# A change to a kernel

A Trainium2 kernel in raw Bass for eight cores. Each change is traced through the code before it is run; then its result is given, and at the end why.

## The inputs

From the reference program:

~~~python
D_MODEL = 1024
BATCH = 8
SEQ = 2048
DEPTH = 2
P_DIM = 256
N_GROUPS = 4
GROUP_WIDTH = D_MODEL // N_GROUPS
HEAD_DIM = 64
N_HEADS = GROUP_WIDTH // HEAD_DIM
DIFF_QK_DIM = HEAD_DIM // 2
MOBA_BLOCK = 256
MOBA_TOPK = 3
Q_BLOCK = 128
GMLP_CHUNK = 128
CONV_WIDTH = 31
FFN_CONV_WIDTH = 3
D_FF = 256 * ((8 * D_MODEL // 3 + 255) // 256)
ROPE_THETA = 10000.0
EPS = 1e-6
def setup_inputs(seed: int = 0) -> dict:
    key = jax.random.key(seed)
    ks = iter(list(jax.random.split(key, 48)))
    L, D, GW = DEPTH, D_MODEL, GROUP_WIDTH
    def nrm(shape, scale):
        return scale * jax.random.normal(next(ks), shape, jnp.float32)
    def gain(shape):
        return 1.0 + nrm(shape, 0.02)
    offsets = jax.random.randint(next(ks), (BATCH, 1), 0, 1024, dtype=jnp.int32)
    positions = offsets + jnp.arange(SEQ, dtype=jnp.int32)[None, :]
    gmlp_bs = 1.0 + nrm((L, N_HEADS, GMLP_CHUNK), 0.01)
    return {
        "x": nrm((BATCH, SEQ, D), 1.0),
        "p": nrm((L, BATCH, SEQ, P_DIM), 1.0),
        "positions": positions,
        "pre_mix_norm": gain((L, D)),
        "w_in": nrm((L, D, 10 * GW), D ** -0.5),
        "gmlp_ln_g": gain((L, GW)),
        "gmlp_ln_b": nrm((L, GW), 0.02),
        "gmlp_ws": nrm((L, N_HEADS, GMLP_CHUNK, GMLP_CHUNK), GMLP_CHUNK ** -0.5),
        "gmlp_bs": gmlp_bs,
        "conv_dw_w": nrm((L, CONV_WIDTH, GW), CONV_WIDTH ** -0.5),
        "conv_dw_b": nrm((L, GW), 0.02),
        "conv_ln_g": gain((L, GW)),
        "conv_ln_b": nrm((L, GW), 0.02),
        "conv_pw_w": nrm((L, GW, GW), GW ** -0.5),
        "conv_pw_b": nrm((L, GW), 0.02),
        "diff_lq1": nrm((L, DIFF_QK_DIM), 0.1),
        "diff_lk1": nrm((L, DIFF_QK_DIM), 0.1),
        "diff_lq2": nrm((L, DIFF_QK_DIM), 0.1),
        "diff_lk2": nrm((L, DIFF_QK_DIM), 0.1),
        "diff_subln_g": gain((L, HEAD_DIM)),
        "out_norm_a": gain((L, GW)),
        "out_norm_b": gain((L, GW)),
        "out_norm_c": gain((L, GW)),
        "w_out": nrm((L, N_GROUPS * GW, D), (N_GROUPS * GW) ** -0.5),
        "post_mix_norm": gain((L, D)),
        "pre_ffn_norm": gain((L, D)),
        "w_up": nrm((L, D, 2 * D_FF), D ** -0.5),
        "ffn_conv_w": nrm((L, FFN_CONV_WIDTH, 2 * D_FF), FFN_CONV_WIDTH ** -0.5),
        "ffn_conv_b": nrm((L, 2 * D_FF), 0.02),
        "w_down": nrm((L, D_FF, D), D_FF ** -0.5),
        "post_ffn_norm": gain((L, D)),
        "pe_gate_norm": gain((L, D)),
        "w_pe_gate": nrm((L, D, D), D ** -0.5),
        "w_pe_proj": nrm((L, P_DIM, D), P_DIM ** -0.5),
    }
~~~

## The kernel

This version passes the check below. Parts that the changes do not touch are left out, as marked.

~~~python
import math
import numpy as np
from contextlib import ExitStack
import concourse.bass as bass
import concourse.mybir as mybir
from concourse.bass_utils import run_bass_kernel_spmd
F32 = mybir.dt.float32
BF16 = mybir.dt.bfloat16
I32 = mybir.dt.int32
AF = mybir.ActivationFunctionType
ALU = mybir.AluOpType
AX = mybir.AxisListType
L = 2
D = 1024
SEQ = 2048
GW = 256
DFF = 2816
NJ = DFF // 128
NT = 4
TW = 512
MASK = 30000.0
BIGG = 1.0e6
EPS = 1e-6
class Sig:
    def __init__(self, sem, known):
        self.sem = sem
        self.n = 0
        self.known = known
        self.seen = {}
    def tick(self, *key):
        self.n += 1
        self.seen[key] = self.n
        return self.sem, 1
    def tick16(self, *key):
        self.n += 16
        self.seen[key] = self.n
        return self.sem, 16
    def at(self, *key):
        if self.known is None:
            return self.sem, 1
        return self.sem, self.known[key]
class Banks:
    def __init__(self, banks):
        self.banks = banks
        self.i = 0
        self.home = {}
        self.freed = [None] * len(banks)
    def take(self, key, freed_by):
        b = self.i % len(self.banks)
        self.i += 1
        self.home[key] = self.banks[b]
        before, self.freed[b] = self.freed[b], freed_by
        return self.banks[b], before
    def of(self, *key):
        return self.home[key]
# ... lines 56 to 61 left out
    def rotT(block):
        h = block // 2
        m = np.zeros((128, 128), np.float32)
        for b0 in range(0, 128, block):
            for i in range(h):
                m[b0 + i + h, b0 + i] = -1.0
                m[b0 + i, b0 + i + h] = 1.0
        return m
# ... lines 70 to 82 left out
    cf = np.concatenate([tril, pmask, invf64[:, None], invf32[:, None], gmask], axis=1).astype(np.float32)
    ind = (-MASK) * (np.arange(SEQ)[None, :] // 256 == np.arange(8)[:, None]).astype(np.float32)
    return np.ascontiguousarray(cmat), np.ascontiguousarray(cf), np.ascontiguousarray(ind)
def _fm(v, c):
    return np.ascontiguousarray(np.asarray(v, np.float32).reshape(c, 128).T)
def _host_params(inp):
# ... lines 89 to 100 left out
    for l in range(L):
        for cc in range(2):
            for hh in range(2):
                gb[l, cc, hh * 64:(hh + 1) * 64, :] = np.tile(bs[l, 2 * cc + hh], 4)[None, :]
    wsT = np.ascontiguousarray(np.asarray(inp["gmlp_ws"], np.float32).transpose(0, 1, 3, 2))
    return np.ascontiguousarray(pv.astype(np.float32)), np.ascontiguousarray(glnb), gb, wsT
PV_OFF = {}
def _pv_layout():
    o = 0
    for name, n in (("vd", L * 5 * 8), ("vg", L * 7 * 2), ("wdw", L * 2 * 31), ("fcw", L * 44 * 3), ("fcb", L * 44), ("gsub", L), ("lamv", L * 4 * 32)):
        PV_OFF[name] = o
        o += n
    return o
PV_N = _pv_layout()
def build(known=None):
    nc = bass.Bass("TRN2", target_bir_lowering=False)
    def din(name, shape, dt=F32):
        return nc.dram_tensor(name, list(shape), dt, kind="ExternalInput").ap()
# ... lines 119 to 135 left out
    out_d = nc.dram_tensor("outT", [D, SEQ], F32, kind="ExternalOutput").ap()
    wup_s = nc.dram_tensor("wup_s", [L, NJ, 128, 8 * 2 * 128], BF16, kind="Internal").ap()
    wdn_s = nc.dram_tensor("wdn_s", [L, 8, 128, NJ * 128], BF16, kind="Internal").ap()
    es = ExitStack()
    sigs = {}
    with es:
        def sig(name):
            s = Sig(es.enter_context(nc.semaphore(name)), None if known is None else known[name])
            sigs[name] = s
            return s
        def tile_(stack, name, cols, dt=F32):
            return stack.enter_context(nc.sbuf_tensor(name, [128, cols], dt))[:, :]
        xT = tile_(es, "xT_sb", 8 * SEQ).rearrange("p (c s) -> p c s", c=8)
        hT = tile_(es, "hT_sb", 8 * SEQ, BF16).rearrange("p (c s) -> p c s", c=8)
        cmat = tile_(es, "cmat_sb", 768, BF16)
        IDENT, ONES, BLK2, R64, R32, TRI = [cmat[:, i * 128:(i + 1) * 128] for i in range(6)]
        cf = tile_(es, "cf_sb", 262)
        TRIL = cf[:, 0:128]
        PMASK = cf[:, 128:256].rearrange("p (q n) -> p q n", n=8)
        INVF = [cf[:, 256:257], cf[:, 257:258]]
        GMASK = cf[:, 258:262]
        pv = tile_(es, "pv_sb", PV_N)
        def PVv(name, n):
            return pv[:, PV_OFF[name]:PV_OFF[name] + n]
        vd = PVv("vd", L * 5 * 8).rearrange("p (l v c) -> p l v c", l=L, v=5)
        vg = PVv("vg", L * 7 * 2).rearrange("p (l v c) -> p l v c", l=L, v=7)
        wdw = PVv("wdw", L * 2 * 31).rearrange("p (l c k) -> p l c k", l=L, c=2)
        fcw = PVv("fcw", L * 44 * 3).rearrange("p (l j k) -> p l j k", l=L, j=44)
        fcb = PVv("fcb", L * 44).rearrange("p (l j) -> p l j", l=L)
        gsub = PVv("gsub", L)
        lamv = PVv("lamv", L * 4 * 32).rearrange("p (l v k) -> p l v k", l=L, v=4)
        lnv = tile_(es, "lnv", 512)
        rstd = tile_(es, "rstd", 512)
# ... lines 169 to 175 left out
        ph = ExitStack()
# ... lines 177 to 181 left out
        ph = ExitStack()
# ... lines 183 to 185 left out
        PA = [tile_(ph, "PA%d" % i, 512, BF16) for i in range(4)]
# ... lines 187 to 194 left out
        kmb = tile_(ph, "kmb", 16, BF16)
        ph.close()
        ph = ExitStack()
        Kd = tile_(ph, "Kd", SEQ, BF16)
        vaugD = tile_(ph, "vaugD", 16 * 2 * 128, BF16).rearrange("p (s h d) -> p s h d", s=16, h=2)
        Qd = [tile_(ph, "Qd%d" % i, 512, BF16) for i in range(NT)]
        PD = [tile_(ph, "PD%d" % i, 512, BF16) for i in range(4)]
        zbD = [tile_(ph, "zbD%d" % i, 512, BF16) for i in range(2)]
        t1D = tile_(ph, "t1D", 512)
        t2D = tile_(ph, "t2D", 512)
        rdenD = tile_(ph, "rdenD", 512)
        ods = [tile_(ph, "ods%d" % i, 512) for i in range(2)]
        Qm = [[tile_(ph, "Qm%d_%d" % (i, g), 512, BF16) for g in range(4)] for i in range(2)]
        ph.close()
        ph = ExitStack()
        uT = tile_(ph, "uT", 2 * SEQ, BF16).rearrange("p (c s) -> p c s", c=2)
        vgl = tile_(ph, "vgl", 16 * 256, BF16).rearrange("p (n d) -> p n d", n=16)
        glnb = tile_(ph, "glnb_sb", 512).rearrange("p (v d) -> p v d", v=2)
        gb = tile_(ph, "gb_sb", 1024).rearrange("p (c s) -> p c s", c=2)
        wsf = tile_(ph, "wsf", 512).rearrange("p (h i) -> p h i", h=4)
        wsb = tile_(ph, "wsb", 512, BF16).rearrange("p (h i) -> p h i", h=4)
        stats = tile_(ph, "stats", 16 * 6)
        mv = tile_(ph, "mv", 32).rearrange("p (n k) -> p n k", k=2)
        rsd = tile_(ph, "rsd", 16)
        vtmp = tile_(ph, "vtmp", 256)
# ... lines 220 to 222 left out
        ph = ExitStack()
# ... lines 224 to 233 left out
        ph = ExitStack()
# ... lines 235 to 237 left out
        ph = ExitStack()
# ... lines 239 to 247 left out
        ph = ExitStack()
# ... lines 249 to 254 left out
        psb = [es.enter_context(nc.psum_tensor("ps%d" % i, [128, 512], F32))[:, :] for i in range(8)]
        A = Banks(psb[0:4])
        B = Banks(psb[4:8])
# ... lines 258 to 260 left out
        ld_up = [sig("ld_up%d" % i) for i in range(3)]
        ld_dn = [sig("ld_dn%d" % i) for i in range(3)]
        ld_pe = sig("ld_pe")
        ld_wg = [sig("ld_wg%d" % i) for i in range(4)]
        precast = sig("precast")
        st_out = sig("st_out")
        nstat, proj, rot, vps, gps, tps, score, pvm = [sig(n) for n in ("pe_nstat", "pe_proj", "pe_rot", "pe_vps", "pe_gate", "pe_tps", "pe_score", "pe_pv")]
        dconv, mmix, outp, upp, dnp, pgate, pemb, pwm = [sig(n) for n in ("pe_dconv", "pe_mmix", "pe_out", "pe_up", "pe_down", "pe_pgate", "pe_pemb", "pe_pw")]
        nsq, nln, nrs, zcp, vcp, qbc, ex, fin = [sig(n) for n in ("act_nsq", "act_nln", "act_nrs", "act_zcp", "act_vcp", "act_qbias", "act_exp", "act_fin")]
        tabs, lame, gel, ln2, sgm, cyc, sil_, pwc = [sig(n) for n in ("act_sin", "act_lam", "act_gelu", "act_ln2", "act_sig", "act_conv", "act_silu", "act_pw")]
        ycp_a, ucp, utap, hsave, ggl, psg = [sig(n) for n in ("act_ycp", "act_ucp", "act_utap", "act_halo", "act_ffgelu", "act_psig")]
        nout, rtab, qk1, qk2, qkr, kmean, gate, bst = [sig(n) for n in ("dve_nout", "dve_rtab", "dve_qk1", "dve_qk2", "dve_qkr", "dve_kmean", "dve_gate", "dve_bst")]
        msets, ofin, lamd, odd, qms, wsm, bnst, vlt, vlo, smx = [sig(n) for n in ("dve_set", "dve_ofin", "dve_lam", "dve_od", "dve_qm", "dve_ws", "dve_bn", "dve_vlt", "dve_vln", "dve_smix")]
        dia, glu, cst, ynm, ycp_v, xad, hcp, tp1, tp0, fmul, pmul, padd = [sig(n) for n in ("dve_diag", "dve_glu", "dve_cstat", "dve_yn", "dve_ycp", "dve_xadd", "dve_hcp", "dve_tap1", "dve_tap0", "dve_fmul", "dve_pmul", "dve_padd")]
        def sl(t):
            return slice(t * TW, (t + 1) * TW)
        SQ, SQ_BEFORE, RS_BEFORE = {}, {}, {}
        squares, scaled = [], []
        def plan_norm(key, C, last_use):
            for c in range(C):
                SQ[key, c] = sq[len(squares) % 3]
                if len(squares) >= 3:
                    SQ_BEFORE[key, c] = squares[-3]
                squares.append((key, c))
            if scaled:
                RS_BEFORE[key] = scaled[-1]
            scaled.append((key, last_use))
# ... lines 288 to 309 left out
        def done_norm0(l):
            return nout.at(("x", l, 0, 3), 7)
        def done_moba(l):
            return nout.at(("a", l, 3), 1)
        def done_diff(l):
            return nout.at(("d", l, 1, 3), 0)
        def done_gmlp(l):
            return nout.at(("b", l, 3), 1)
        def done_conv(l):
            return nout.at(("c", l, 3), 1)
        def done_out(l):
            return xad.at("o", l, 3, 7)
        def done_ffn(l):
            return xad.at("f", l, 3, 7)
        def done_gate(l):
            return padd.at(l, 7, 3)
        WORDER = (0, 1, 2, 7, 8, 9, 3, 4, 5, 6)
        NB_IN = len(WORDER)
        NB_ALL = NB_IN + 4 * NT
        DSCALE = 32.0 ** -0.5
        def wblock(i):
            return ws[i % 4]
        def loaded(l, i):
            return ld_ws[i % 4].at(l, i)
        def pe_norm(e, key, C, lhs):
            bank, before = B.take(key, (nrs, key))
            if before is not None:
                e.wait_ge(*before[0].at(*before[1:]))
            for c in range(C):
                e.wait_ge(*nsq.at(key, c))
                e.matmul(bank, lhsT=lhs, rhs=SQ[key, c], start=c == 0, stop=c == C - 1).then_inc(*nstat.tick(key, c))
        def pe_take(e, banks, key, freed_by):
            bank, before = banks.take(key, freed_by)
            if before is not None:
                e.wait_ge(*before[0].at(*before[1:]))
            return bank
        def pe_proj(e, key, w, cs, t, freed_by):
            bank = pe_take(e, A, key, freed_by)
            for kc in range(7):
                e.matmul(bank, lhsT=w[:, kc, cs], rhs=hT[:, kc, sl(t)], start=kc == 0, stop=False)
            e.matmul(bank, lhsT=w[:, 7, cs], rhs=hT[:, 7, sl(t)], start=False, stop=True).then_inc(*proj.tick(*key))
        def pe_rope(e, key, RM, zb):
            bank = pe_take(e, A, ("rot",) + key, (qk2,) + key)
            e.wait_ge(*zcp.at(*key))
            e.matmul(bank, lhsT=RM, rhs=zb, start=True, stop=True).then_inc(*rot.tick(*key))
        def pe_vproj(e, grp, l, c, w):
            cs = slice(c * 128, (c + 1) * 128)
            for g in range(4):
                bank = pe_take(e, A, ("v", grp, l, c, g), (vcp, grp, l, c, g))
                for s4 in range(4):
                    s = g * 4 + s4
                    for kc in range(8):
                        i = e.matmul(bank[:, s4 * 128:(s4 + 1) * 128], lhsT=hT[:, kc, s * 128:(s + 1) * 128], rhs=w[:, kc, cs], start=kc == 0, stop=kc == 7)
                i.then_inc(*vps.tick(grp, l, c, g))
        def zb_slot(zbs, c, kind, t):
            return zbs[(c * 8 + (4 if kind == "q" else 0) + t) % 2]
        def pe_moba(e, l):
            e.wait_ge(*tabs.at(l, 0, "C"))
            wq, wk, wv = wblock(0), wblock(1), wblock(2)
            for c in range(2):
# ... lines 370 to 378 left out
                for qt in range(NT):
# ... lines 380 to 382 left out
                    for hh in range(2):
                        bank = pe_take(e, A, ("g", l, c, qt, hh), (gate, l, c, qt, hh))
                        e.wait_ge(*qkr.at(*key, hh))
                        for j in range(4):
                            i = e.matmul(bank[:, j * 8:(j + 1) * 8], lhsT=Qa[qt][hh][0:64, j * 128:(j + 1) * 128], rhs=kmb[0:64, hh * 8:(hh + 1) * 8], start=True, stop=True)
# ... lines 388 to 393 left out
                for qt in range(NT):
                    for hh in range(2):
                        O = pe_take(e, B, ("O", "a", l, c, qt, hh), (ofin, "a", l, c, qt, hh))
# ... lines 397 to 399 left out
                        for kt in range(nk + 2):
                            if kt < nk:
# ... lines 402 to 405 left out
                                if jd >= 0:
                                    i = e.matmul(bank[:, c0:c0 + 128], lhsT=IDENT, rhs=TRI, start=False, stop=True)
                                i.then_inc(*score.tick("a", l, c, qt, hh, kt))
                            if kt >= 2:
                                k2 = kt - 2
                                c0 = max(0, 128 * (k2 - 4 * qt))
                                e.wait_ge(*ex.at("a", l, c, qt, hh, k2))
                                e.matmul(O[:, c0:512], lhsT=vaugA[:, k2, hh, :], rhs=PA[p_slot("a", c, qt, hh, k2)][:, c0:512], start=k2 == 0, stop=k2 == nk - 1).then_inc(*pvm.tick("a", l, c, qt, hh, k2))
            for t in range(NT):
                pe_norm(e, ("a", l, t), 2, ONES)
        P_AT, P_BEFORE = {}, {}
# ... lines 417 to 428 left out
        def p_slot(grp, *name):
            return P_AT[(grp,) + name]
        def pe_diff(e, l):
            e.wait_ge(*tabs.at(l, 1, "C"))
            wq, wk, wv = wblock(3), wblock(4), wblock(5)
            for c in range(2):
# ... lines 435 to 439 left out
                    pe_rope(e, key, R32, zb_slot(zbD, c, "k", t))
                e.wait_ge(*loaded(l, 5))
                pe_vproj(e, "d", l, c, wv)
                e.wait_ge(*loaded(l, 3))
                for qt in range(NT):
                    key = ("d", l, c, "q", qt)
                    pe_proj(e, key, wq, cs, qt, (zcp,) + key)
                    pe_rope(e, key, R32, zb_slot(zbD, c, "q", qt))
                for qt in range(NT):
                    for hh in range(2):
                        O = [pe_take(e, B, ("O", "d", l, c, qt, hh, m), (ofin, "d", l, c, qt, hh, m)) for m in range(2)]
                        nk = 4 * qt + 4
                        e.wait_ge(*qms.at(l, c, qt, 3))
                        for kt in range(nk + 1):
                            for m in range(2):
                                if kt < nk:
                                    jd = kt - 4 * qt
                                    c0 = max(0, 128 * jd)
                                    bank = pe_take(e, A, ("s", "d", l, c, qt, hh, kt, m), (ex, "d", l, c, qt, hh, kt, m))
                                    i = e.matmul(bank[:, c0:512], lhsT=Kd[:, kt * 128:(kt + 1) * 128], rhs=Qm[qt % 2][hh * 2 + m][:, c0:512], start=True, stop=jd < 0)
                                    if jd >= 0:
                                        i = e.matmul(bank[:, c0:c0 + 128], lhsT=IDENT, rhs=TRI, start=False, stop=True)
                                    i.then_inc(*score.tick("d", l, c, qt, hh, kt, m))
                            for m in range(2):
                                if kt >= 1:
                                    k2 = kt - 1
                                    c0 = max(0, 128 * (k2 - 4 * qt))
                                    e.wait_ge(*ex.at("d", l, c, qt, hh, k2, m))
                                    e.matmul(O[m][:, c0:512], lhsT=vaugD[:, k2, hh, :], rhs=PD[p_slot("d", c, qt, hh, k2, m)][:, c0:512], start=k2 == 0, stop=k2 == nk - 1).then_inc(*pvm.tick("d", l, c, qt, hh, k2, m))
                        if hh == 0 and qt > 0:
                            pe_norm(e, ("d", l, c, qt - 1), 1, BLK2)
                pe_norm(e, ("d", l, c, NT - 1), 1, BLK2)
        def pe_gmlp(e, l):
# ... lines 473 to 486 left out
            for t in range(NT):
                pss = [pe_take(e, A, ("mm", l, t, cc), (smx, l, t, cc, 0)) for cc in range(2)]
                for s4 in range(4):
                    n = t * 4 + s4
                    e.wait_ge(*vlo.at(l, n))
                    for cc in range(2):
                        for hh in range(2):
# ... lines 494 to 533 left out
        def ycp(dc):
            return ycp_a if dc % 2 == 0 else ycp_v
# ... lines 536 to 604 left out
        def act_norm(e, key, C, src, ready, n_feat, eps=EPS):
            for c in range(C):
                if ready is not None:
                    e.wait_ge(*ready(c))
                if (key, c) in SQ_BEFORE:
                    e.wait_ge(*nstat.at(*SQ_BEFORE[key, c]))
                e.activation(out=SQ[key, c], in_=src(c), func=AF.Square).then_inc(*nsq.tick(key, c))
            act_rstd(e, key, nstat.at(key, C - 1), B.of(*key), 1.0 / n_feat, eps)
        def act_rstd(e, key, ready, src, scale, eps):
            e.wait_ge(*ready)
            if key in RS_BEFORE:
                e.wait_ge(*nrs.at(RS_BEFORE[key][0]))
            e.activation(out=lnv, in_=src, func=AF.Ln, scale=scale, bias=eps).then_inc(*nln.tick(key))
            e.wait_ge(*nln.at(key))
            if key in RS_BEFORE:
                use = RS_BEFORE[key][1]
                e.wait_ge(*use[0].at(*use[1:]))
            e.activation(out=rstd, in_=lnv, func=AF.Exp, scale=-0.5).then_inc(*nrs.tick(key))
        def act_zcopy(e, key, zb, before):
            e.wait_ge(*proj.at(*key))
            if before is not None:
                e.wait_ge(*rot.at(*before))
                e.wait_ge(*qk1.at(*before))
            e.activation(out=zb, in_=A.of(*key), func=AF.Copy).then_inc(*zcp.tick(*key))
        def zb_before(grp, l, c, kind, t):
            n = c * 8 + (4 if kind == "q" else 0) + t - 2
            if n < 0:
                return None
            return (grp, l, n // 8, "q" if n % 8 >= 4 else "k", n % 4)
        def act_vcopy(e, grp, l, c, vaug):
            for g in range(4):
                e.wait_ge(*vps.at(grp, l, c, g))
                if c > 0:
                    e.wait_ge(*pvm.at(*last_pv(grp, l, c - 1)))
                else:
                    e.wait_ge(*msets.at(grp, l))
                e.activation(out=vaug[:, g * 4:(g + 1) * 4, :, 0:64], in_=A.of("v", grp, l, c, g).rearrange("p (s h d) -> p s h d", s=4, h=2), func=AF.Copy).then_inc(*vcp.tick(grp, l, c, g))
        def last_pv(grp, l, c):
            return (grp, l, c, NT - 1, 1, 4 * NT - 1) + ((1,) if grp == "d" else ())
        def act_recip(e, O, ready, rden, before, name):
            e.wait_ge(*ready)
            if before is not None:
                e.wait_ge(*before)
            e.activation(out=rden[0:64, :], in_=O[64:128, :], func=AF.Ln).then_inc(*fin.tick(*name, "ln"))
            e.wait_ge(*fin.at(*name, "ln"))
            e.activation(out=rden[0:64, :], in_=rden[0:64, :], func=AF.Exp, scale=-1.0).then_inc(*fin.tick(*name, "exp"))
        def act_tables(e, l, which):
            for tab, dst in (("S", ropeS), ("C", ropeC)):
                e.wait_ge(*rtab.at(l, which, tab))
                e.activation(out=dst, in_=ropev, func=AF.Sin, scale=2 * math.pi * (1 - 1e-6)).then_inc(*tabs.tick(l, which, tab))
# ... lines 655 to 756 left out
        def act_ycopies(e, grp, l, t, yt, ready, bank):
            for dc in range(0, 8, 2):
                e.wait_ge(*ready(dc))
                if t > 0:
                    e.wait_ge(*xad.at(grp, l, t - 1, dc))
                e.activation(out=yt[:, dc, :], in_=bank(dc), func=AF.Copy).then_inc(*ycp_a.tick(grp, l, t, dc))
        def act_out(e, l):
            e.wait_ge(*done_conv(l))
            for t in range(NT):
                act_ycopies(e, "o", l, t, yt_o, lambda dc: outp.at(l, t, dc), lambda dc: B_or_A("o", l, t, dc))
                act_norm(e, ("o", l, t), 8, lambda c: yt_o[:, c, :], lambda c: ycp(c).at("o", l, t, c), D)
        def B_or_A(*key):
            return A.of(*key) if key in A.home else B.of(*key)
# ... lines 770 to 795 left out
        def act_gelu(e, l, t, j):
            e.wait_ge(*tp0.at(l, t, j, 0))
            e.activation(out=cvo[j % 2][0], in_=cvo[j % 2][0], func=AF.Gelu_apprx_tanh).then_inc(*ggl.tick(l, t, j))
        def act_gate(e, l):
            e.wait_ge(*done_ffn(l))
            for t in range(NT):
                act_norm(e, ("x", l, 4, t), 8, lambda c: xT[:, c, sl(t)], None, D)
            for dc in range(8):
                for t in range(NT):
                    n = dc * NT + t
                    e.wait_ge(*pgate.at(l, dc, t))
                    if n >= 2:
                        e.wait_ge(*pmul.at(l, *divmod(n - 2, NT)))
                    e.activation(out=sgt[n % 2], in_=A.of("pg", l, dc, t), func=AF.Sigmoid).then_inc(*psg.tick(l, dc, t))
# ... lines 810 to 826 left out
        def dve_norm(e, key, C, src, dst, gain):
            e.wait_ge(*nrs.at(key))
            for c in range(C):
                e.scalar_tensor_tensor(out=dst(c), in0=src(c), scalar=gain(c), in1=rstd, op0=ALU.mult, op1=ALU.mult).then_inc(*nout.tick(key, c))
        def dve_tables(e, l, which):
            e.wait_ge(*ld_pos.at(l, which))
            for tab, shift in (("S", 0.0), ("C", 0.25)):
                if tab == "C":
                    e.wait_ge(*tabs.at(l, which, "S"))
                e.tensor_scalar(out=ropev, in0=posi, scalar1=INVF[which], scalar2=shift, op0=ALU.mult, op1=ALU.add).then_inc(*rtab.tick(l, which, tab, 0))
                e.wait_ge(*rtab.at(l, which, tab, 0))
                e.tensor_copy(out=ropek, in_=ropev).then_inc(*rtab.tick(l, which, tab, 1))
                e.wait_ge(*rtab.at(l, which, tab, 1))
                e.tensor_tensor(out=ropev, in0=ropev, in1=ropek, op=ALU.subtract).then_inc(*rtab.tick(l, which, tab))
        def dve_rope12(e, key, zb, t, t1, t2):
            e.wait_ge(*zcp.at(*key))
            if (("r",) + key) in ROPE_BEFORE:
                e.wait_ge(*qkr.at(*ROPE_BEFORE[("r",) + key]))
            e.tensor_tensor(out=t1, in0=zb, in1=ropeC[:, sl(t)], op=ALU.mult).then_inc(*qk1.tick(*key))
            e.wait_ge(*rot.at(*key))
            e.tensor_tensor(out=t2, in0=A.of("rot", *key), in1=ropeS[:, sl(t)], op=ALU.mult).then_inc(*qk2.tick(*key))
            e.wait_ge(*qk2.at(*key))
        ROPE_BEFORE = {}
# ... lines 850 to 854 left out
        def dve_moba(e, l):
            e.wait_ge(*tabs.at(l, 0, "C"))
            e.memset(vaugA[:, :, :, 64:128], 1.0).then_inc(*msets.tick("a", l))
            e.memset(bstg4, 0.0).then_inc(*msets.tick("b", l))
            for c in range(2):
                for t in range(NT):
                    key = ("a", l, c, "k", t)
                    dve_rope12(e, key, zb_slot(zbA, c, "k", t), t, t1A, t2A)
                    for hh in range(2):
                        if c > 0 and t == 0:
                            e.wait_ge(*score.at("a", l, 0, NT - 1, hh, 4 * NT - 1))
                        e.tensor_tensor(out=Kaug[hh][0:64, sl(t)], in0=t1A[hh * 64:(hh + 1) * 64, :], in1=t2A[hh * 64:(hh + 1) * 64, :], op=ALU.add).then_inc(*qkr.tick(*key, hh))
                for hh in range(2):
                    e.wait_ge(*qkr.at("a", l, c, "k", NT - 1, hh))
                    if c > 0:
                        e.wait_ge(*gps.at(l, c - 1, NT - 1, hh))
                    e.tensor_reduce(out=kmf[0:64, hh * 8:(hh + 1) * 8], in_=Kaug[hh][0:64, :].rearrange("p (n k) -> p n k", k=256), axis=AX.X, op=ALU.add).then_inc(*kmean.tick(l, c, hh, 0))
                    e.wait_ge(*kmean.at(l, c, hh, 0))
                    e.tensor_scalar(out=kmb[0:64, hh * 8:(hh + 1) * 8], in0=kmf[0:64, hh * 8:(hh + 1) * 8], scalar1=1.0 / 256, scalar2=None, op0=ALU.mult).then_inc(*kmean.tick(l, c, hh, 1))
                for qt in range(NT):
                    key = ("a", l, c, "q", qt)
                    dve_rope12(e, key, zb_slot(zbA, c, "q", qt), qt, t1A, t2A)
                    for hh in range(2):
                        if c > 0:
                            e.wait_ge(*score.at("a", l, c - 1, qt, hh, 4 * qt + 3))
                        e.tensor_tensor(out=Qa[qt][hh][0:64, :], in0=t1A[hh * 64:(hh + 1) * 64, :], in1=t2A[hh * 64:(hh + 1) * 64, :], op=ALU.add).then_inc(*qkr.tick(*key, hh))
                    for hh in range(2):
                        name = (l, c, qt, hh)
# ... lines 883 to 900 left out
                for qt in range(NT):
                    for hh in range(2):
                        name = ("a", l, c, qt, hh)
                        e.wait_ge(*fin.at(*name, "exp"))
                        e.tensor_tensor(out=catT[hh * 64:(hh + 1) * 64, c, sl(qt)], in0=B.of("O", *name)[0:64, :], in1=rdenA[0:64, :], op=ALU.mult).then_inc(*ofin.tick(*name))
            for t in range(NT):
                dve_norm(e, ("a", l, t), 2, lambda c: catT[:, c, sl(t)], lambda c: catT[:, c, sl(t)], lambda c: vg[:, l, 4, c:c + 1])
        def dve_lambda(e, l):
            lam_init = 0.8 - 0.6 * math.exp(-0.3 * l)
            e.tensor_tensor(out=prod[:, 0:32], in0=lamv[:, l, 0, :], in1=lamv[:, l, 1, :], op=ALU.mult).then_inc(*lamd.tick(l, "p0"))
            e.tensor_tensor(out=prod[:, 32:64], in0=lamv[:, l, 2, :], in1=lamv[:, l, 3, :], op=ALU.mult).then_inc(*lamd.tick(l, "p1"))
            e.wait_ge(*lamd.at(l, "p1"))
            e.tensor_reduce(out=lt[:, 0:2], in_=prod.rearrange("p (n k) -> p n k", k=32), axis=AX.X, op=ALU.add).then_inc(*lamd.tick(l, "sum"))
            e.wait_ge(*lame.at(l))
            e.tensor_tensor(out=lt[:, 4:5], in0=lt[:, 3:4], in1=lt[:, 2:3], op=ALU.subtract).then_inc(*lamd.tick(l, "dif"))
            e.wait_ge(*lamd.at(l, "dif"))
            e.tensor_scalar(out=lt[:, 5:6], in0=lt[:, 4:5], scalar1=-lam_init, scalar2=None, op0=ALU.add).then_inc(*lamd.tick(l, "neg"))
            e.tensor_scalar(out=lt[:, 6:7], in0=gsub[:, l:l + 1], scalar1=1.0 - lam_init, scalar2=None, op0=ALU.mult).then_inc(*lamd.tick(l, "gs"))
        def dve_qmask(e, l, c, qt):
            for g in range(4):
                if qt >= 2:
                    e.wait_ge(*score.at("d", l, c, qt - 2, 1, 4 * (qt - 2) + 3, 1))
                elif c > 0:
                    e.wait_ge(*score.at("d", l, c - 1, qt + 2, 1, 4 * (qt + 2) + 3, 1))
                e.tensor_scalar(out=Qm[qt % 2][g], in0=Qd[qt], scalar1=GMASK[:, g:g + 1], scalar2=None, op0=ALU.mult).then_inc(*qms.tick(l, c, qt, g))
        def dve_diff(e, l):
            e.wait_ge(*tabs.at(l, 1, "C"))
            dve_lambda(e, l)
            e.wait_ge(*lamd.at(l, "gs"))
            e.memset(vaugD[:, :, :, 64:128], 1.0).then_inc(*msets.tick("d", l))
            for c in range(2):
                for t in range(NT):
                    key = ("d", l, c, "k", t)
                    dve_rope12(e, key, zb_slot(zbD, c, "k", t), t, t1D, t2D)
                    if c > 0 and t == 0:
                        e.wait_ge(*score.at("d", l, 0, NT - 1, 1, 4 * NT - 1, 1))
                        e.wait_ge(*odd.at(l, 0, NT - 1, 1))
                    e.tensor_tensor(out=Kd[:, sl(t)], in0=t1D, in1=t2D, op=ALU.add).then_inc(*qkr.tick(*key, 0))
                for qt in range(NT):
                    key = ("d", l, c, "q", qt)
                    dve_rope12(e, key, zb_slot(zbD, c, "q", qt), qt, t1D, t2D)
                    if c > 0:
                        e.wait_ge(*qms.at(l, c - 1, qt, 3))
                    e.tensor_tensor(out=Qd[qt], in0=t1D, in1=t2D, op=ALU.add).then_inc(*qkr.tick(*key, 0))
                e.wait_ge(*qkr.at("d", l, c, "q", NT - 1, 0))
                dve_qmask(e, l, c, 0)
                for qt in range(NT):
                    for hh in range(2):
                        hs = slice(hh * 64, (hh + 1) * 64)
                        if (qt, hh) != (0, 0):
                            e.wait_ge(*odd.at(l, c, *((qt, 0) if hh else (qt - 1, 1))))
                        for m, tt in ((0, t1D), (1, t2D)):
                            name = ("d", l, c, qt, hh, m)
                            e.wait_ge(*fin.at(*name, "exp"))
                            e.tensor_tensor(out=tt[0:64, :], in0=B.of("O", *name)[0:64, :], in1=rdenD[0:64, :], op=ALU.mult).then_inc(*ofin.tick(*name))
                        e.wait_ge(*ofin.at("d", l, c, qt, hh, 1))
                        if qt >= 2:
                            e.wait_ge(*nout.at(("d", l, c, qt - 2), 0))
                        elif c > 0:
                            e.wait_ge(*nout.at(("d", l, c - 1, qt + 2), 0))
                        e.scalar_tensor_tensor(out=ods[qt % 2][hs, :], in0=t2D[0:64, :], scalar=lt[0:64, 5:6], in1=t1D[0:64, :], op0=ALU.mult, op1=ALU.add).then_inc(*odd.tick(l, c, qt, hh))
                        if hh == 0 and qt > 0:
                            dve_norm(e, ("d", l, c, qt - 1), 1, lambda _: ods[(qt - 1) % 2], lambda _: catT[:, 6 + c, sl(qt - 1)], lambda _: lt[:, 6:7])
                        if hh == 0 and qt + 1 < NT:
                            dve_qmask(e, l, c, qt + 1)
                dve_norm(e, ("d", l, c, NT - 1), 1, lambda _: ods[(NT - 1) % 2], lambda _: catT[:, 6 + c, sl(NT - 1)], lambda _: lt[:, 6:7])
        def dve_gmlp(e, l):
            e.wait_ge(*done_diff(l))
            e.wait_ge(*ld_g.at(l))
            for h in range(4):
                e.tensor_tensor(out=wsb[:, h, :], in0=wsf[:, h, :], in1=TRIL, op=ALU.mult).then_inc(*wsm.tick(l, h))
            for n in range(16):
                e.wait_ge(*gel.at("v", l, n // 2))
                e.bn_stats(out=stats[:, n * 6:(n + 1) * 6], in_=vgl[:, n, :]).then_inc(*bnst.tick(l, n, "stats"))
                e.wait_ge(*bnst.at(l, n, "stats"))
                e.bn_aggr(out=mv[:, n, :], in_=stats[:, n * 6:(n + 1) * 6]).then_inc(*bnst.tick(l, n, "aggr"))
            e.wait_ge(*ln2.at(l, "exp"))
            for t in range(NT):
                for s4 in range(4):
                    n = t * 4 + s4
                    if n > 0:
                        e.wait_ge(*vlo.at(l, n - 1))
                    e.tensor_scalar(out=vtmp, in0=vgl[:, n, :], scalar1=mv[:, n, 0:1], scalar2=rsd[:, n:n + 1], op0=ALU.subtract, op1=ALU.mult).then_inc(*vlt.tick(l, n, 0))
                    e.wait_ge(*vlt.at(l, n, 0))
                    e.tensor_tensor(out=vtmp, in0=vtmp, in1=glnb[:, 0, :], op=ALU.mult).then_inc(*vlt.tick(l, n, 1))
                    e.wait_ge(*vlt.at(l, n, 1))
                    if n >= 2:
                        e.wait_ge(*mmix.at(l, n - 2))
                    e.tensor_tensor(out=vln[n % 2], in0=vtmp, in1=glnb[:, 1, :], op=ALU.add).then_inc(*vlo.tick(l, n))
                for cc in range(2):
                    e.wait_ge(*mmix.at(l, 4 * t + 3))
                    if t > 0 or cc > 0:
                        e.wait_ge(*smx.at(l, *((t, 0) if cc else (t - 1, 1)), 1))
                    e.tensor_tensor(out=stmp, in0=A.of("mm", l, t, cc), in1=gb[:, cc, :], op=ALU.add).then_inc(*smx.tick(l, t, cc, 0))
                    e.wait_ge(*smx.at(l, t, cc, 0))
                    e.wait_ge(*gel.at("u", l, t, cc))
                    e.tensor_tensor(out=catT[:, 2 + cc, sl(t)], in0=stmp, in1=uT[:, cc, sl(t)], op=ALU.mult).then_inc(*smx.tick(l, t, cc, 1))
            for t in range(NT):
                dve_norm(e, ("b", l, t), 2, lambda c: catT[:, 2 + c, sl(t)], lambda c: catT[:, 2 + c, sl(t)], lambda c: vg[:, l, 5, c:c + 1])
        def dve_conv(e, l):
            e.wait_ge(*done_gmlp(l))
            e.memset(ybuf[:, 0:32], 0.0).then_inc(*dia.tick(l, "pad"))
            for cc in range(2):
                if cc > 0:
                    e.wait_ge(*dconv.at(l, 0, NT - 1))
                for k in range(31):
                    e.tensor_scalar(out=diag[:, k, :], in0=IDENT, scalar1=wdw[:, l, cc, k:k + 1], scalar2=None, op0=ALU.mult).then_inc(*dia.tick(l, cc, k))
                for t in range(NT):
                    e.wait_ge(*sgm.at(l, cc, t))
                    e.wait_ge(*proj.at("ca", l, cc, t))
                    e.tensor_tensor(out=ybuf[:, 32 + t * TW:32 + (t + 1) * TW], in0=A.of("ca", l, cc, t), in1=sg, op=ALU.mult).then_inc(*glu.tick(l, cc, t))
            for t in range(NT):
                key = ("ln", l, t)
                e.wait_ge(*nstat.at(("ln1", l, t), 1))
                if t > 0:
                    e.wait_ge(*ynm.at(l, t - 1, 1))
                e.tensor_scalar(out=mstat, in0=B.of("ln1", l, t), scalar1=1.0 / GW, scalar2=None, op0=ALU.mult).then_inc(*cst.tick(l, t, 0))
                e.wait_ge(*cst.at(l, t, 0))
                if t > 0:
                    e.wait_ge(*nln.at(("ln", l, t - 1)))
                e.tensor_tensor(out=m2, in0=mstat, in1=mstat, op=ALU.mult).then_inc(*cst.tick(l, t, 1))
                e.wait_ge(*cst.at(l, t, 1))
                e.wait_ge(*nstat.at(key, 1))
                e.scalar_tensor_tensor(out=m2, in0=B.of("ln2", l, t), scalar=1.0 / GW, in1=m2, op0=ALU.mult, op1=ALU.subtract).then_inc(*cst.tick(l, t, 2))
                e.wait_ge(*nrs.at(key))
                for cc in range(2):
                    if t > 0 or cc > 0:
                        e.wait_ge(*sil_.at(l, *((t, 0) if cc else (t - 1, 1))))
                    e.tensor_tensor(out=yn, in0=cy[:, cc, sl(t)], in1=mstat, op=ALU.subtract).then_inc(*cst.tick(l, t, 3 + cc))
                    e.wait_ge(*cst.at(l, t, 3 + cc))
                    e.tensor_tensor(out=yn, in0=yn, in1=rstd, op=ALU.mult).then_inc(*ynm.tick(l, t, cc))
            for t in range(NT):
                dve_norm(e, ("c", l, t), 2, lambda c: catT[:, 4 + c, sl(t)], lambda c: catT[:, 4 + c, sl(t)], lambda c: vg[:, l, 6, c:c + 1])
        def dve_post(e, grp, l, t, yt, vi, ready, bank):
            for dc in range(1, 8, 2):
                e.wait_ge(*ready(dc))
                if t > 0:
                    e.wait_ge(*xad.at(grp, l, t - 1, dc))
                e.tensor_copy(out=yt[:, dc, :], in_=bank(dc)).then_inc(*ycp_v.tick(grp, l, t, dc))
            dve_norm(e, (grp, l, t), 8, lambda c: yt[:, c, :], lambda c: yt[:, c, :], lambda c: vd[:, l, vi, c:c + 1])
            for dc in range(8):
                e.wait_ge(*nout.at((grp, l, t), dc))
                e.tensor_tensor(out=xT[:, dc, sl(t)], in0=xT[:, dc, sl(t)], in1=yt[:, dc, :], op=ALU.add).then_inc(*xad.tick(grp, l, t, dc))
        def dve_out(e, l):
            e.wait_ge(*done_conv(l))
            for t in range(NT):
                dve_post(e, "o", l, t, yt_o, 1, lambda dc: outp.at(l, t, dc), lambda dc: A.of("o", l, t, dc))
        def dve_ffn(e, l):
# ... lines 1049 to 1054 left out
            for t in range(NT):
                for j in range(NJ):
                    n = t * NJ + j
                    s = j % 2
                    for gi in range(2):
# ... lines 1060 to 1066 left out
                        e.wait_ge(*utap.at(l, t, j, gi))
                        e.scalar_tensor_tensor(out=tap[s][gi], in0=ub[s][gi][:, 1:513], scalar=fcw[:, l, jj, 1:2], in1=tap[s][gi], op0=ALU.mult, op1=ALU.add).then_inc(*tp1.tick(l, t, j, gi))
                        e.wait_ge(*tp1.at(l, t, j, gi))
                        if n >= 2:
                            e.wait_ge(*fmul.at(l, *divmod(n - 2, NJ)))
                        e.scalar_tensor_tensor(out=cvo[s][gi], in0=ub[s][gi][:, 0:512], scalar=fcw[:, l, jj, 0:1], in1=tap[s][gi], op0=ALU.mult, op1=ALU.add).then_inc(*tp0.tick(l, t, j, gi))
                    if held is not None:
                        dve_fmul(e, l, *held)
# ... lines 1075 to 1078 left out
        def dve_fmul(e, l, t, j):
            e.wait_ge(*ggl.at(l, t, j))
            e.wait_ge(*tp0.at(l, t, j, 1))
            if t > 0:
                e.wait_ge(*dnp.at(l, t - 1, 7))
            e.tensor_tensor(out=fT[:, j, :], in0=cvo[j % 2][0], in1=cvo[j % 2][1], op=ALU.mult).then_inc(*fmul.tick(l, t, j))
        def dve_gate(e, l):
            e.wait_ge(*done_ffn(l))
# ... lines 1087 to 1131 left out
        def pool_block(e, l, i):
            if i >= 4:
                e.wait_ge(*freed_block(l, i - 4))
            if i < NB_IN:
                src = w_in_d[l].rearrange("(k p) n -> p k n", p=128)[:, :, WORDER[i] * 256:(WORDER[i] + 1) * 256]
            else:
                db = (i - NB_IN) % 4
                src = w_out_d[l].rearrange("(k p) n -> p k n", p=128)[:, :, db * 256:(db + 1) * 256]
            e.dma_start(out=wblock(i), in_=src).then_inc(*ld_ws[i % 4].tick16(l, i))
# ... lines 1141 to 1199 left out
        def sp_up(e, l, n):
            if n >= 3:
                e.wait_ge(*upp.at(l, *divmod(n - 3, NJ), 1))
            e.dma_start(out=wups[n % 3].rearrange("p k g n -> p (k g n)"), in_=wup_s[l, n % NJ]).then_inc(*ld_up[n % 3].tick16(l, n))
        def sp_down(e, l, n):
            if n >= 3:
                e.wait_ge(*dnp.at(l, *divmod(n - 3, 8)))
            e.dma_start(out=wdns[n % 3].rearrange("p j n -> p (j n)"), in_=wdn_s[l, n % 8]).then_inc(*ld_dn[n % 3].tick16(l, n))
# ... lines 1208 to 1214 left out
_CACHE = {}
def _prep_inputs(inp):
    cmat, cf, ind = _host_consts()
# ... lines 1218 to 1232 left out
def kernel(**inputs):
    if "nc" not in _CACHE:
        _CACHE["nc"] = build(build()[1])[0]
    nc = _CACHE["nc"]
    maps = _prep_inputs(inputs)
    res = run_bass_kernel_spmd(nc, maps, core_ids=list(range(8)))
    out = np.stack([np.asarray(r["outT"], np.float32).T for r in res.results], axis=0)
    return np.ascontiguousarray(out)
~~~

## The check

Each version is built for the chip and then run in the instruction-level simulator with its race detector on. The run must end, and the outputs must be finite and agree with the reference within bounds. A version can fail by a data race, a semaphore race, a deadlock, NaN or inf, wrong values, a read of memory that it has not written, or a refusal by the build. The simulator fills memory that was never written with NaN and refuses most reads of bytes that still belong to an earlier tile.

## Change 1, to the kernel above

~~~diff
--- before.py
+++ after.py
@@ -153,7 +153,6 @@
         TRIL = cf[:, 0:128]
         PMASK = cf[:, 128:256].rearrange("p (q n) -> p q n", n=8)
         INVF = [cf[:, 256:257], cf[:, 257:258]]
-        GMASK = cf[:, 258:262]
         pv = tile_(es, "pv_sb", PV_N)
         def PVv(name, n):
             return pv[:, PV_OFF[name]:PV_OFF[name] + n]
@@ -204,7 +203,6 @@
         t2D = tile_(ph, "t2D", 512)
         rdenD = tile_(ph, "rdenD", 512)
         ods = [tile_(ph, "ods%d" % i, 512) for i in range(2)]
-        Qm = [[tile_(ph, "Qm%d_%d" % (i, g), 512, BF16) for g in range(4)] for i in range(2)]
         ph.close()
         ph = ExitStack()
         uT = tile_(ph, "uT", 2 * SEQ, BF16).rearrange("p (c s) -> p c s", c=2)
@@ -270,7 +268,7 @@
         tabs, lame, gel, ln2, sgm, cyc, sil_, pwc = [sig(n) for n in ("act_sin", "act_lam", "act_gelu", "act_ln2", "act_sig", "act_conv", "act_silu", "act_pw")]
         ycp_a, ucp, utap, hsave, ggl, psg = [sig(n) for n in ("act_ycp", "act_ucp", "act_utap", "act_halo", "act_ffgelu", "act_psig")]
         nout, rtab, qk1, qk2, qkr, kmean, gate, bst = [sig(n) for n in ("dve_nout", "dve_rtab", "dve_qk1", "dve_qk2", "dve_qkr", "dve_kmean", "dve_gate", "dve_bst")]
-        msets, ofin, lamd, odd, qms, wsm, bnst, vlt, vlo, smx = [sig(n) for n in ("dve_set", "dve_ofin", "dve_lam", "dve_od", "dve_qm", "dve_ws", "dve_bn", "dve_vlt", "dve_vln", "dve_smix")]
+        msets, ofin, lamd, odd, wsm, bnst, vlt, vlo, smx = [sig(n) for n in ("dve_set", "dve_ofin", "dve_lam", "dve_od", "dve_ws", "dve_bn", "dve_vlt", "dve_vln", "dve_smix")]
         dia, glu, cst, ynm, ycp_v, xad, hcp, tp1, tp0, fmul, pmul, padd = [sig(n) for n in ("dve_diag", "dve_glu", "dve_cstat", "dve_yn", "dve_ycp", "dve_xadd", "dve_hcp", "dve_tap1", "dve_tap0", "dve_fmul", "dve_pmul", "dve_padd")]
         def sl(t):
             return slice(t * TW, (t + 1) * TW)
@@ -449,14 +447,15 @@
                     for hh in range(2):
                         O = [pe_take(e, B, ("O", "d", l, c, qt, hh, m), (ofin, "d", l, c, qt, hh, m)) for m in range(2)]
                         nk = 4 * qt + 4
-                        e.wait_ge(*qms.at(l, c, qt, 3))
+                        e.wait_ge(*qkr.at("d", l, c, "q", qt, 0))
                         for kt in range(nk + 1):
                             for m in range(2):
                                 if kt < nk:
                                     jd = kt - 4 * qt
                                     c0 = max(0, 128 * jd)
                                     bank = pe_take(e, A, ("s", "d", l, c, qt, hh, kt, m), (ex, "d", l, c, qt, hh, kt, m))
-                                    i = e.matmul(bank[:, c0:512], lhsT=Kd[:, kt * 128:(kt + 1) * 128], rhs=Qm[qt % 2][hh * 2 + m][:, c0:512], start=True, stop=jd < 0)
+                                    g = slice(hh * 64 + m * 32, hh * 64 + m * 32 + 32)
+                                    i = e.matmul(bank[:, c0:512], lhsT=Kd[g, kt * 128:(kt + 1) * 128], rhs=Qd[qt][g, c0:512], start=True, stop=jd < 0, tile_position=(hh * 64 + m * 32, 0))
                                     if jd >= 0:
                                         i = e.matmul(bank[:, c0:c0 + 128], lhsT=IDENT, rhs=TRI, start=False, stop=True)
                                     i.then_inc(*score.tick("d", l, c, qt, hh, kt, m))
@@ -916,13 +915,6 @@
             e.wait_ge(*lamd.at(l, "dif"))
             e.tensor_scalar(out=lt[:, 5:6], in0=lt[:, 4:5], scalar1=-lam_init, scalar2=None, op0=ALU.add).then_inc(*lamd.tick(l, "neg"))
             e.tensor_scalar(out=lt[:, 6:7], in0=gsub[:, l:l + 1], scalar1=1.0 - lam_init, scalar2=None, op0=ALU.mult).then_inc(*lamd.tick(l, "gs"))
-        def dve_qmask(e, l, c, qt):
-            for g in range(4):
-                if qt >= 2:
-                    e.wait_ge(*score.at("d", l, c, qt - 2, 1, 4 * (qt - 2) + 3, 1))
-                elif c > 0:
-                    e.wait_ge(*score.at("d", l, c - 1, qt + 2, 1, 4 * (qt + 2) + 3, 1))
-                e.tensor_scalar(out=Qm[qt % 2][g], in0=Qd[qt], scalar1=GMASK[:, g:g + 1], scalar2=None, op0=ALU.mult).then_inc(*qms.tick(l, c, qt, g))
         def dve_diff(e, l):
             e.wait_ge(*tabs.at(l, 1, "C"))
             dve_lambda(e, l)
@@ -940,15 +932,15 @@
                     key = ("d", l, c, "q", qt)
                     dve_rope12(e, key, zb_slot(zbD, c, "q", qt), qt, t1D, t2D)
                     if c > 0:
-                        e.wait_ge(*qms.at(l, c - 1, qt, 3))
+                        e.wait_ge(*score.at("d", l, c - 1, qt, 1, 4 * qt + 3, 1))
                     e.tensor_tensor(out=Qd[qt], in0=t1D, in1=t2D, op=ALU.add).then_inc(*qkr.tick(*key, 0))
-                e.wait_ge(*qkr.at("d", l, c, "q", NT - 1, 0))
-                dve_qmask(e, l, c, 0)
                 for qt in range(NT):
                     for hh in range(2):
                         hs = slice(hh * 64, (hh + 1) * 64)
                         if (qt, hh) != (0, 0):
                             e.wait_ge(*odd.at(l, c, *((qt, 0) if hh else (qt - 1, 1))))
+                        else:
+                            e.wait_ge(*qkr.at("d", l, c, "q", NT - 1, 0))
                         for m, tt in ((0, t1D), (1, t2D)):
                             name = ("d", l, c, qt, hh, m)
                             e.wait_ge(*fin.at(*name, "exp"))
@@ -961,8 +953,6 @@
                         e.scalar_tensor_tensor(out=ods[qt % 2][hs, :], in0=t2D[0:64, :], scalar=lt[0:64, 5:6], in1=t1D[0:64, :], op0=ALU.mult, op1=ALU.add).then_inc(*odd.tick(l, c, qt, hh))
                         if hh == 0 and qt > 0:
                             dve_norm(e, ("d", l, c, qt - 1), 1, lambda _: ods[(qt - 1) % 2], lambda _: catT[:, 6 + c, sl(qt - 1)], lambda _: lt[:, 6:7])
-                        if hh == 0 and qt + 1 < NT:
-                            dve_qmask(e, l, c, qt + 1)
                 dve_norm(e, ("d", l, c, NT - 1), 1, lambda _: ods[(NT - 1) % 2], lambda _: catT[:, 6 + c, sl(NT - 1)], lambda _: lt[:, 6:7])
         def dve_gmlp(e, l):
             e.wait_ge(*done_diff(l))
~~~

### Trace

1. Hunks in order.
- `GMASK` removed; `cf` keeps 262 columns.
- `Qm` (eight 512-column BF16 tiles) removed; it was the last tile of its phase.
- Semaphore `qms` and its name removed from paired lists.
- `pe_diff`: the wait becomes `qkr("d", l, c, "q", qt, 0)`; the score matmul takes a 32-partition slice of `Kd` and `Qd[qt]` with `tile_position=(hh*64+m*32, 0)`.
- `dve_qmask` removed.
- `dve_diff`: the c=1 guard on `Qd[qt]` becomes a `score` wait; the `qkr` wait moves into an `else` at (qt,hh)=(0,0); both `dve_qmask` calls go.

2. Names and layout. In the printed lines `GMASK`, `Qm` and `qms` had no other users. `act_diff`, `scalar_program` and parts of `pe_diff` are left out, so a remaining use there cannot be examined. The semaphore lists lose one entry on each side: nine names on the left, nine strings on the right, in the same order (`odd`/"dve_od", then `wsm`/"dve_ws"). `Qm` stood last before `ph.close()`, so `Kd`, `vaugD`, `Qd`, `PD`, `ods` keep their places and later phases restart from the same base. Space only shrinks, by 8 × 1024 = 8192 bytes per partition.

3. Does the slice compute the same product? Formerly the contraction ran over 128 rows with the rows outside group `hh*2+m` zeroed in `Qm`. Now `g` is rows 0:32 for (0,0), 32:64 for (0,1), 64:96 for (1,0), 96:128 for (1,1). `GMASK[:, g]` came from `_host_consts`, whose `gmask` line is left out. The reference constants give `DIFF_QK_DIM` = 32 and `HEAD_DIM` = 64, and `PV` uses `vaugD[:, k2, hh, :]`, so head hh is rows hh*64 onward and half m is 32 rows inside it. That matches. Could the mask have carried the 32^-0.5 factor? `DSCALE` is defined separately inside `build` and no printed line uses it; its use is in left-out lines. Nothing printed puts a scale into `gmask`, so this remains a small unknown.

4. Operand legality. `lhsT=Kd[g, kt*128:(kt+1)*128]` is [32,128], `rhs=Qd[qt][g, c0:512]` is [32, 512-c0], and the output is [128, 512-c0] in one bank. Both inputs are BF16 in SBUF and start at the same partition. The position's row is that partition: 0, 32, 64 or 96. Its column is 0, and the output starts at PSUM partition 0. The Trainium skill's TensorE page requires exactly this match, with 0/32/64/96 as the allowed starts. At (1,1) the slice 96:128 ends at the last partition. The `IDENT`/`TRI` matmul keeps its full 128 rows. No illegal operand appears.

5. PSUM accumulation on the diagonal. For qt=1, kt=5: jd=1, c0=128. The first matmul has `start=True, stop=False`, writing columns 128:512 on all 128 partitions; M=128 covers four quadrants, so it clears the bank's bits and sets those of columns 128:512. The second, `start=False`, adds `TRI` on 128:256, where the bits are set. For qt=0, kt=3, c0=384 both cover 384:512. For kt<4*qt the single matmul has `stop=True`. The sum is right.

6. Could two row tiles meet in one bank? For kt=0, m=0 and m=1 take successive entries of `A`; four banks rotate, so rows 0:32 write one bank and rows 32:64 the next. A bank comes back after four takes, and `pe_take` then waits on `ex` of its former tile, which follows the finished matmul. The m=0 and m=1 streams thus may overlap in the array but not in a bank. The remaining same-bank pair is the 32-row matmul followed by the full-array `IDENT` matmul. Its weights need all row groups, including the one in use. The skill states that matmuls start and complete in program order, and its collision measurement concerns different row tiles of one tiling mode. This pair is a full-array tile after a row tile, a case the Trainium skill does not state directly. Program order within one engine covers the accumulation as printed; some doubt stays.

7. Does the PE read `Qd` and `Kd` after their writers? `qkr` is incremented only by DVE. In c=0 the ticks run four for k (t=0..3), then four for q. Waiting for q,0 follows all four `Kd` writes; q,3 follows everything. Each increment sits on the add that writes the whole `Qd[qt]`, so rows `g` are written for every group. The MOBA ticks on the same semaphore come earlier in DVE's order, so the value can be reached only by this tick. For `vaugD`, the four V banks of `A` are retaken for the q projections, and `pe_take` waits `vcp` for each; the memset of columns 64:128 is behind `msets` in `act_vcopy`.

8. Rewriting `Qd` at c=1. The last reader of `Qd[qt]` at c=0 is hh=1, kt=4*qt+3, m=1. The wait names `score("d", l, 0, qt, 1, 4*qt+3, 1)`: for qt=0 kt=3, for qt=3 kt=15. The tick is on `i`, here the `TRI` matmul after the `Qd` read. PE matmuls complete in order, so hh=0 and m=0 are finished too. `Kd` is rewritten behind its own `score(..., 3, 1, 15, 1)`. Closed.

9. Waits lost with `dve_qmask`. The `qkr` q,3 wait also ordered the final rope adds' reads of `t1D`/`t2D` before their rewriting at (0,0). The new `else` restores precisely that, ahead of the m loop. For (0,1) and (1,0), `odd` covers (0,0) and (0,1); for (3,1) it covers (3,0). At c=1 the first `t1D` write follows the closing `dve_norm`, whose `nrs` needs the squares of `ods`; those need both `odd` results, as the left-out `act_diff` must arrange, and no changed line touches that chain.

10. PE running ahead. At qt=1 it formerly waited for a mask issued after DVE finished (0,0); now only for `qkr` q,1. What else limited it? `O` banks in `B` wait `ofin`, norm banks wait `nrs`, and score banks wait `ex`; each guard covers its own bank's reader, and `PV` waits `ex` per tile. `PD` reuse is kept in `P_BEFORE`, partly left out but independent of `qms` in what is printed. Removing the old wait relies on none of its timing.

11. Deadlock. At c=1 DVE waits on c=0 scores, which PE issued before any c=1 projection and whose `O` banks DVE already drained by `ofin`. At (0,0), `qkr` q,3 is DVE's own earlier increment. PE's `qkr` waits are met before DVE enters its output loop, so no cycle forms.

12. Across phases and layers, `Qd` is now read by PE. `done_diff` is `nout(("d", l, 1, 3), 0)`, behind `nrs`, behind `nstat` of the final `pe_norm`, issued after every score matmul. In-order PE completion puts the last `Qd` read before it, just as for `Kd`, so the GMLP phase's guarded reuse holds; DVE's printed `wait_ge(*done_diff(l))` shows the guard there.

13. Weighing. No printed line yields a fault. The riskiest new access is the row-tiled read of `Qd[qt][g]`, closed by the `qkr` wait, and its rewrite by the `score` wait. Residual risk lies in the 32-row tile followed by a full-array add in one bank and in the left-out mask constant. The forecast is a pass.

Verdict before the run: it passes the check (chance of passing: 85 in 100).

### Result

The version passed the check. It also gave the right result on a Trainium2 chip.

## Why change 1 passed

A near version failed with a data race:

~~~text
RaceCondition: Single-core race (core 0)
WRITE(t1D) without proper synchronization with prior op READ(t1D) which is DVE instruction #285, but this WRITE is only synchronized with DVE instructions through #284.
Prior Instruction I-24501 : DVE TensorTensor out=[dt.bfloat16@Qd3_set:[[512, 128], [1, 512]]] in=[dt.float32@t1D_set:[[512, 128], [1, 512]], dt.float32@t2D_set:[[512, 128], [1, 512]]] op=AluOpType.add  update:S[dve_qkr]++1
Current Instruction I-24503 : DVE TensorTensor out=[dt.float32@t1D_set:[[512, 64], [1, 512]]] in=[dt.float32@ps4_set:[[512, 64], [1, 512]], dt.float32@rdenD_set:[[512, 64], [1, 512]]] op=AluOpType.mult  update:S[dve_ofin]++1
~~~

From that version to this one:

~~~diff
--- before.py
+++ after.py
@@ -940,4 +940,6 @@
                         if (qt, hh) != (0, 0):
                             e.wait_ge(*odd.at(l, c, *((qt, 0) if hh else (qt - 1, 1))))
+                        else:
+                            e.wait_ge(*qkr.at("d", l, c, "q", NT - 1, 0))
                         for m, tt in ((0, t1D), (1, t2D)):
                             name = ("d", l, c, qt, hh, m)
~~~

The easiest break was the hidden job of the removed `dve_qmask` block. The wait just before `dve_qmask(e, l, c, 0)`, `qkr.at("d", l, c, "q", NT - 1, 0)`, also kept the last rope add's read of `t1D` and `t2D` ahead of the output loop, which overwrites them. The version keeps that wait in the `else` at (qt, hh) = (0, 0).

The near version lacks only that branch. Its message shows the add that writes `Qd3` reading `t1D`, and the multiply by `rdenD` writing `t1D`, synchronized only through #284 while the reader is #285. Waiting for `fin` does not help: of `qkr`, the scores of qt = 0 wait for q,0, not q,3. Likely #284 is the preceding rope multiply, covered by the `qk2` wait.

The deciding rule comes from the message: issue order on one DVE queue does not order a read before a later write. The Trainium skill warns that the VectorE drain is no data-visibility fence, though its measured cases are reads after writes.

The new PE reads are held too: `qkr` precedes the scores, and `score.at("d", l, c - 1, qt, 1, 4 * qt + 3, 1)` precedes the rewrite of `Qd[qt]`.

The trace in hindsight. The forecast was right. Step 9 decided it: it named the read of `t1D`/`t2D` by the final rope adds, their rewriting at (0,0), and the `else` that orders them; the near run confirms that line. The recounts hold: 8 × 1024 = 8192 bytes, nine names, `kt` 3 and 15, `c0` 128 and 384. Step 3 rested on the left-out `gmask` line and the inferred head layout; steps 9, 10 and 12 leaned in part on left-out `act_diff`, `P_BEFORE` or phase lines. The pass and the chip result settle the doubt about the mask constant, and show the 32-row tile followed by the full-array add giving right values in those runs; they state no general rule for that pair.

To carry over. When a helper and its preceding same-engine wait are removed, list every buffer that wait protected besides the helper's own, and check that the next write to each still waits for the last read, even on the same VectorE queue.
